# A change to a kernel

A Trainium2 kernel in Tile. Each change is traced through the code before it is run; then its result is given, and at the end why.

## The inputs

From the reference program:

~~~python
D_MODEL = 1024
BATCH = 1
SEQ = 1024
DEPTH = 1
N_NSA_HEADS = 8
N_KV_HEADS = 2
GQA_GROUP = N_NSA_HEADS // N_KV_HEADS
HEAD_DIM = 64
NSA_WIDTH = N_NSA_HEADS * HEAD_DIM
KV_WIDTH = N_KV_HEADS * HEAD_DIM
N_BRANCHES = 3
N_GATES = N_BRANCHES * N_NSA_HEADS
CMP_BLOCK = 32
CMP_STRIDE = 16
CMP_HIDDEN = 4 * HEAD_DIM
SLC_BLOCK = 64
SLC_TOPK = 16
N_LOCAL_BLOCKS = 2
WINDOW = 512
Q_BLOCK = 128
GMLP_WIDTH = D_MODEL - NSA_WIDTH
N_GMLP_GROUPS = 8
GMLP_GROUP_DIM = GMLP_WIDTH // N_GMLP_GROUPS
GMLP_CHUNK = 128
IN_WIDTH = NSA_WIDTH + 6 * KV_WIDTH + N_GATES + 2 * GMLP_WIDTH
D_FF = ((8 * D_MODEL + 3 * 256 - 1) // (3 * 256)) * 256
N_BUCKETS = 32
REL_MAX_DISTANCE = 128
RMS_EPS = 1e-6
LN_EPS = 1e-5
kernel_name = "nsa_gmlp_parallel_hybrid"
gather_blocks = jax.vmap(jax.vmap(lambda blocks, ix: blocks[ix]))
_drawn_inputs = setup_inputs
def setup_inputs(seed: int = 0) -> dict:
    key = jax.random.key(seed)
    ks = jax.random.split(key, 20)
    f32 = jnp.float32
    L = DEPTH
    def nrm(k, shape, scale):
        return jax.random.normal(k, shape, f32) * scale
    def gain(k, shape):
        return 1.0 + 0.05 * jax.random.normal(k, shape, f32)
    return {
        "x": nrm(ks[0], (BATCH, SEQ, D_MODEL), 1.0),
        "rel_bias": nrm(ks[1], (N_BUCKETS, N_NSA_HEADS), 0.5),
        "norm_mix_pre": gain(ks[2], (L, D_MODEL)),
        "norm_mix_post": gain(ks[3], (L, D_MODEL)),
        "norm_ffn_pre": gain(ks[4], (L, D_MODEL)),
        "norm_ffn_post": gain(ks[5], (L, D_MODEL)),
        "w_in": nrm(ks[6], (L, D_MODEL, IN_WIDTH), D_MODEL ** -0.5),
        "cmp_pos_k": nrm(ks[7], (L, CMP_BLOCK, HEAD_DIM), 0.1),
        "cmp_w1_k": nrm(ks[8], (L, CMP_BLOCK * HEAD_DIM, CMP_HIDDEN), (CMP_BLOCK * HEAD_DIM) ** -0.5),
        "cmp_w2_k": nrm(ks[9], (L, CMP_HIDDEN, HEAD_DIM), CMP_HIDDEN ** -0.5),
        "cmp_pos_v": nrm(ks[10], (L, CMP_BLOCK, HEAD_DIM), 0.1),
        "cmp_w1_v": nrm(ks[11], (L, CMP_BLOCK * HEAD_DIM, CMP_HIDDEN), (CMP_BLOCK * HEAD_DIM) ** -0.5),
        "cmp_w2_v": nrm(ks[12], (L, CMP_HIDDEN, HEAD_DIM), CMP_HIDDEN ** -0.5),
        "gmlp_ln_g": gain(ks[13], (L, GMLP_WIDTH)),
        "gmlp_ln_b": nrm(ks[14], (L, GMLP_WIDTH), 0.02),
        "gmlp_w_s": nrm(ks[15], (L, N_GMLP_GROUPS, GMLP_CHUNK, GMLP_CHUNK), GMLP_CHUNK ** -0.5),
        "gmlp_b_s": gain(ks[16], (L, N_GMLP_GROUPS, GMLP_CHUNK)),
        "w_out": nrm(ks[17], (L, D_MODEL, D_MODEL), D_MODEL ** -0.5),
        "w_gate_up": nrm(ks[18], (L, D_MODEL, 2 * D_FF), D_MODEL ** -0.5),
        "w_down": nrm(ks[19], (L, D_FF, D_MODEL), D_FF ** -0.5),
    }
def setup_inputs(seed=0):
    import zlib
    import numpy as np
    out = dict(_drawn_inputs(seed))
    spreads = {}
    factors = {'cmp_pos_k': 8.0, 'gmlp_ln_b': 6.888}
    for name, (base, spread) in spreads.items():
        noise = np.random.default_rng([zlib.crc32(name.encode()), seed]).standard_normal(out[name].shape)
        drawn = base * np.exp(spread * noise) if base else spread * noise
        out[name] = jnp.asarray(drawn.astype(out[name].dtype))
    for name, factor in factors.items():
        out[name] = (out[name] * factor).astype(out[name].dtype)
    return out
~~~

## The kernel

This version passes the check below. Parts that the changes do not touch are left out, as marked.

~~~python
from contextlib import ExitStack
import numpy as np
import concourse.bass as bass
import concourse.tile as tile
from concourse import mybir
from concourse._compat import with_exitstack
F32 = mybir.dt.float32
F32R = mybir.dt.float32r
BF16 = mybir.dt.bfloat16
AF = mybir.ActivationFunctionType
ALU = mybir.AluOpType
PSUM = bass.MemoryType.PSUM
DRAM = bass.MemoryType.DRAM
P = 128
S = 1024
D = 1024
NT = S // P
KD = D // P
H = 8
G = 2
R = 4
DH = 64
NCMP = 63
DFF = 2816
NF = DFF // P
BW = 272
BIG = 1.0e30
BIGI = 1.0e29
RMS_EPS = 1e-6
LN_EPS = 1e-5
C_Q, C_KC, C_VC, C_KS, C_VS, C_KW, C_VW, C_GATE, C_U, C_V = (
    0, 512, 640, 768, 896, 1024, 1152, 1280, 1304, 1816)
A_CHUNKS = {
# ... lines 34 to 60 left out
def trunk_kernel(ctx, tc, x, rel_bias, norm_mix_pre, norm_mix_post, norm_ffn_pre, norm_ffn_post, w_in,
# ... lines 62 to 67 left out
    def pool(name, bufs, side=None, **kw):
        if side is not None:
            kw["side"] = side
        g = tc.tile_pool(name=name, bufs=bufs, reuse_waits="tile", **kw)
        return g, g.__enter__()
    def close(g):
        if isinstance(g, Ring):
            for p, _ in g.stack[::-1]:
                close(p)
        else:
            g.__exit__(None, None, None)
    class Ring:
        def __init__(self, name, n, side=None, **kw):
            self.stack = [pool(f"{name}{i}", 1, side, **kw) for i in range(n)]
            self.pools = list(self.stack)
            self.turn = 0
        def tile(self, shape, dtype, name):
            p = self.pools[self.turn % len(self.pools)][1]
            self.turn += 1
            return p.tile(shape, dtype, name=name)
    const = ctx.enter_context(tc.tile_pool(name="const", bufs=1))
    small = ctx.enter_context(tc.tile_pool(name="small", bufs=4))
    rings = {}
    psp = {}
    dram = ctx.enter_context(tc.tile_pool(name="dram", bufs=1, space=DRAM))
    TAGS = {"a": 3, "t": 3, "p": 1, "w": 1}
    turns = {}
    def turn(key, tags):
        n = turns.get(key, 0)
        turns[key] = n + 1
        return bank(tags[n % len(tags)])
    def bank(tag):
        return psp[tag][1].tile([P, 512], F32, name="ps_" + tag)
    for tag in ("a", "w", "t", "p"):
        psp[tag] = pool("ps_" + tag, TAGS[tag], space=PSUM)
    for tag in ("whi", "wlo"):
        rings[tag] = Ring(tag, 8)
    state = {"dma": 0}
    def dma(out_, in_):
        state["dma"] ^= 1
        nc.sync.dma_start(out=out_, in_=in_)
    ident = const.tile([P, P], F32, name="ident")
    mhalf = const.tile([P, 1], F32, name="mhalf")
    nc.gpsimd.memset(mhalf, -0.5)
    act_warm = const.tile([P, 1], F32, name="act_warm")
    nc.scalar.activation(act_warm, mhalf, AF.Square)
    gates = const.tile([P, NT, 24], F32, name="gates")
    def fl(ap):
        return ap.bitcast(F32)
    def bcast_load(dst, vec, q=nc.scalar):
        n = vec.shape[0]
        src = bass.AP(tensor=vec.tensor, offset=vec.offset, ap=[[0, P], [1, n]])
        q.dma_start(out=dst, in_=src)
    def wload(src, raw=None, leng=None):
        shp = [P] + list(src.shape[1:])
        if raw is None:
            raw = state["raw"].tile([P, 1024], F32, name="raw")
        n = int(np.prod(shp[1:]))
        def view(t):
            v = t[:, :n]
            return v.rearrange("p (a b) -> p a b", b=shp[2]) if len(shp) == 3 else v
        dma(view(raw), src)
        hi = rings["whi"].tile([P, 1024], F32R, name="whi")
        lo = rings["wlo"].tile([P, 1024], F32R, name="wlo")
        nc.gpsimd.tensor_scalar(hi[:, :n], raw[:, :n], 1.0, 1.0, op0=ALU.mult, op1=ALU.mult)
        (leng or nc.vector).tensor_tensor(lo[:, :n], raw[:, :n], fl(hi[:, :n]), op=ALU.subtract)
        return view(hi), view(lo)
    def split(hi, lo, src, heng="act", leng="dve"):
        if heng == "act":
            nc.scalar.copy(hi, src)
        elif heng == "dve":
            nc.vector.tensor_copy(hi, src)
        else:
            nc.gpsimd.tensor_scalar(hi, src, 1.0, 1.0, op0=ALU.mult, op1=ALU.mult)
        e = nc.vector if leng == "dve" else nc.gpsimd
        e.tensor_tensor(lo, src, fl(hi), op=ALU.subtract)
    def rstd_of(ss, n, eps):
        ms = small.tile([P, 1], F32, name="ms")
        nc.vector.tensor_scalar(ms, ss, 1.0 / n, eps, op0=ALU.mult, op1=ALU.add)
        r = small.tile([P, 1], F32, name="rstd")
        nc.gpsimd.tensor_tensor(r, ms, mhalf, op=ALU.pow)
        return r
    def mm3(ps, sh, sl, mh, ml, first, last):
        nc.tensor.matmul(ps, sh, mh, start=first, stop=False)
        nc.tensor.matmul(ps, sh, ml, start=False, stop=False)
        nc.tensor.matmul(ps, sl, mh, start=False, stop=last)
    q_scr = dram.tile([H, DH, S], F32, name="q_scr")
    gm_scr = dram.tile([2, NT, P, 4, P], F32, name="gm_scr")
    h1_scr = dram.tile([NT, P, D], F32, name="h1_scr")
    h2_scr = [dram.tile([P, KD, 512], F32, name=f"h2_scr{half}") for half in range(2)]
    r_scr = dram.tile([H, 400], F32, name="r_scr")
    hid_scr = dram.tile([2, NF, P, 512], F32, name="hid_scr")
    s_scr = dram.tile([H, P, 400], F32, name="s_scr")
    w_in_v = w_in[0].rearrange("(k p) c -> p k c", p=P)
    g_xT, xh, xl = [], [], []
    for half in range(2):
        g_, xTp = pool(f"xTp{half}", 1, "left")
        g_xT.append(g_)
        xh.append(xTp.tile([P, KD, 512], F32R, name=f"xTh{half}"))
        xl.append(xTp.tile([P, KD, 512], F32R, name=f"xTl{half}"))
    def xT(t):
        ts = slice((t % 4) * P, (t % 4 + 1) * P)
        return xh[t // 4][:, :, ts], xl[t // 4][:, :, ts]
    g_raw, state["raw"] = pool("raw", 2, "left")
    g_gm, gmp = pool("gmp", 1, "right")
    BUF4 = 5
    def t4(name, dtype=F32):
        return gmp.tile([P, 1024], dtype, name=name, tag="t4", bufs=BUF4)
    zvh = gmp.tile([P, 4, 512], F32R, name="zvh")
    zvl = gmp.tile([P, 4, 512], F32R, name="zvl")
    gu = gmp.tile([P, 4, 512], F32, name="gu")
    wsh = gmp.tile([P, H, P], F32R, name="wsh")
    wsl = gmp.tile([P, H, P], F32R, name="wsl")
    lng = gmp.tile([P, 512], F32, name="lng")
    lnb = gmp.tile([P, 512], F32, name="lnb")
    bst = const.tile([P, H], F32, name="bst")
    gpre = gmp.tile([P, D], F32, name="gpre")
    def norm_transpose(xt, g_bc, evac, tmp_pool):
        ss = small.tile([P, 1], F32, name="ss")
        xs = tmp_pool()
        nc.scalar.activation(xs, xt, AF.Square, accum_out=ss)
        r = rstd_of(ss, D, RMS_EPS)
        for b in range(2):
            cs = slice(b * 512, (b + 1) * 512)
            nc.vector.scalar_tensor_tensor(xs[:, cs], xt[:, cs], r, g_bc[:, cs], op0=ALU.mult, op1=ALU.mult)
        for b in range(2):
            ps = bank("t")
            for c in range(4):
                nc.tensor.transpose(ps[:, c * P:(c + 1) * P], xs[:, (4 * b + c) * P:(4 * b + c + 1) * P], ident)
            evac(b, ps.rearrange("p (a b) -> p a b", b=P))
    def norm_in(t):
        tok = slice(t * P, (t + 1) * P)
        xt = t4("xt")
        dma(xt, x[tok, :])
        if t == 0:
            bcast_load(gpre, norm_mix_pre[0])
            nc.sync.dma_start(out=ident, in_=eye)
        dh, dl = xT(t)
        norm_transpose(xt, gpre, lambda b, ps: split(dh[:, 4 * b:4 * b + 4, :], dl[:, 4 * b:4 * b + 4, :], ps),
                       lambda: t4("xs"))
    norm_in(0)
    norm_in(1)
    def proj_weights(c0):
        ts = []
        for kk in range(4):
            h_, l_ = wload(w_in_v[:, 2 * kk:2 * kk + 2, c0:c0 + 512])
            ts += [(h_[:, i], l_[:, i]) for i in range(2)]
        return ts
    wv = proj_weights(C_V)
    wu = proj_weights(C_U)
    bcast_load(lng, gmlp_ln_g[0], nc.sync)
    bcast_load(lnb, gmlp_ln_b[0], nc.sync)
    gffn = const.tile([P, KD], F32, name="gffn")
    def prep_spatial():
        gn = const.tile([KD, P], F32, name="gffn_nat")
        nc.scalar.dma_start(out=gn, in_=norm_ffn_pre[0].rearrange("(k p) -> k p", p=P))
        ps = bank("t")
        nc.tensor.transpose(ps[:, :KD], gn, ident[:KD, :KD])
        nc.vector.tensor_copy(gffn, ps[:, :KD])
        wn = t4("ws_nat")
        wn_v = wn.rearrange("p (g s) -> p g s", s=P)
        nc.scalar.dma_start(out=wn_v, in_=gmlp_w_s[0].rearrange("g t s -> t g s"))
        nc.gpsimd.affine_select(out=wn_v, in_=wn_v, pattern=[[0, H], [-1, P]], compare_op=ALU.is_ge,
                                fill=0.0, base=0, channel_multiplier=1)
        for b in range(2):
            ps = bank("t")
            for c in range(4):
                nc.tensor.transpose(ps[:, c * P:(c + 1) * P], wn_v[:, 4 * b + c, :], ident)
            split(wsh[:, 4 * b:4 * b + 4, :], wsl[:, 4 * b:4 * b + 4, :], ps.rearrange("p (a b) -> p a b", b=P))
        bs_nat = const.tile([H, P], F32, name="bs_nat")
        nc.scalar.dma_start(out=bs_nat, in_=gmlp_b_s[0])
        ps = bank("t")
        nc.tensor.transpose(ps[:, :H], bs_nat, ident[:H, :H])
        nc.vector.tensor_copy(bst, ps[:, :H])
    for half in range(2):
        for n in range(4):
            t = half * 4 + n
            tok = slice(t * P, (t + 1) * P)
            if t + 2 < NT:
                norm_in(t + 2)
            ps = bank("a")
            for k in range(KD):
                mm3(ps, xT(t)[0][:, k, :], xT(t)[1][:, k, :], wv[k][0], wv[k][1], k == 0, k == KD - 1)
            tmp = t4("gv")
            gv, cv = tmp[:, :512], tmp[:, 512:]
            s1 = small.tile([P, 1], F32, name="s1")
            nc.scalar.activation(gv, ps, AF.Gelu_apprx_tanh, accum_out=s1)
            mean = small.tile([P, 1], F32, name="mean")
            nc.vector.tensor_scalar(mean, s1, 1.0 / 512, None, op0=ALU.mult)
            nc.vector.tensor_scalar(cv, gv, mean, None, op0=ALU.subtract)
            s2 = small.tile([P, 1], F32, name="s2")
            nc.scalar.activation(gv, cv, AF.Square, accum_out=s2)
            r = rstd_of(s2, 512, LN_EPS)
            nc.vector.scalar_tensor_tensor(gv, cv, r, lng, op0=ALU.mult, op1=ALU.mult)
            nc.gpsimd.tensor_tensor(gv, gv, lnb, op=ALU.add)
            split(zvh[:, n, :], zvl[:, n, :], gv)
            ps = bank("w")
            for k in range(KD):
                mm3(ps, xT(t)[0][:, k, :], xT(t)[1][:, k, :], wu[k][0], wu[k][1], k == 0, k == KD - 1)
            nc.scalar.activation(gu[:, n, :], ps, AF.Gelu_apprx_tanh)
        if half == 0:
            prep_spatial()
        for g in range(8):
            cs = slice(g * 64, (g + 1) * 64)
            ps = bank("a")
            mm3(ps[:, :256], wsh[:, g, :], wsl[:, g, :], zvh[:, :, cs], zvl[:, :, cs], True, True)
            nc.vector.scalar_tensor_tensor(gu[:, :, cs], ps[:, :256].rearrange("p (n d) -> p n d", d=64),
                                           bst[:, g:g + 1], gu[:, :, cs], op0=ALU.add, op1=ALU.mult)
        for n in range(4):
            t = half * 4 + n
            ps = bank("t")
            for c in range(4):
                nc.tensor.transpose(ps[:, c * P:(c + 1) * P], gu[:, n, c * P:(c + 1) * P], ident)
            gmt = t4("gmt", F32R)
            split(gmt[:, :512], gmt[:, 512:], ps)
            for hl in range(2):
                nc.sync.dma_start(out=gm_scr[hl, t], in_=fl(gmt[:, hl * 512:(hl + 1) * 512]).rearrange(
                    "p (a b) -> p a b", b=P))
    close(g_gm)
    g_u, up_ = pool("U", 1, "left")
    U = up_.tile([P, G, S], F32, name="U")
    g_k, kp = pool("kp", 1, "right")
    KL = 64 + 2 * S
    kt_ = [kp.tile([P, KL], F32R, name=f"kt{g}") for g in range(G)]
    vch = kp.tile([64, G, P], F32R, name="vch")
    g_cm, cmpool = pool("cmp", 1, "right")
    bh = cmpool.tile([P, 16, G, 64], F32R, name="bh")
    bl = cmpool.tile([P, 16, G, 64], F32R, name="bl")
    def proj_t(c0, evac):
        h_, l_ = wload(w_in_v[:, :, c0:c0 + P])
        for hf in range(2):
            ps = turn("proj", "aaaw")
            ts = slice(hf * 512, (hf + 1) * 512)
            for k in range(KD):
                mm3(ps, h_[:, k, :], l_[:, k, :], xh[hf][:, k, :], xl[hf][:, k, :], k == 0, k == KD - 1)
            evac(ps, hf)
    def evac_u(ps, hf):
        for g in range(G):
            src = ps[64 * g:64 * g + 64, :]
            nc.scalar.copy(U[0:64, g, hf * 512:(hf + 1) * 512], src)
            if hf == 0:
                nc.vector.tensor_copy(U[64:128, g, 0:511], src[:, 1:512])
            else:
                nc.vector.tensor_copy(U[64:128, g, 511:1023], src)
    def evac_k(base):
        def f(ps, hf):
            for g in range(G):
                src = ps[64 * g:64 * g + 64, :]
                cs = slice(base + hf * 512, base + (hf + 1) * 512)
                nc.scalar.copy(kt_[g][0:64, cs], src)
                nc.vector.tensor_tensor(kt_[g][64:128, cs], src, fl(kt_[g][0:64, cs]), op=ALU.subtract)
        return f
    def compress(w1, w2, pos, which):
        pn = cmpool.tile([16, P], F32, name="pos_nat", bufs=2)
        nc.scalar.dma_start(out=pn, in_=pos[0].rearrange("(kt jj) d -> kt (jj d)", jj=2))
        ps = bank("t")
        nc.tensor.transpose(ps[:, :16], pn, ident[:16, :16])
        posT = cmpool.tile([P, 16], F32, name="posT", bufs=2)
# ... lines 326 to 335 left out
        ps = bank("p")
# ... lines 337 to 342 left out
        hid = cmpool.tile([P, 256], F32, name="chid", bufs=1)
        nc.scalar.activation(hid, ps[:, :256], AF.Gelu_apprx_tanh)
        ps = bank("t")
        for c in range(2):
            nc.tensor.transpose(ps[:, c * P:(c + 1) * P], hid[:, c * P:(c + 1) * P], ident)
        hT = cmpool.tile([P, 2, 2, P], F32R, name="chidT", bufs=1)
        split(hT[:, 0], hT[:, 1], ps[:, :256].rearrange("p (a b) -> p a b", b=P))
        w2r = cmpool.tile([P, 2, DH], F32, name="w2r", bufs=1)
        nc.scalar.dma_start(out=w2r, in_=w2[0].rearrange("(k p) d -> p k d", p=P))
        w2s = cmpool.tile([P, 2, 2, DH], F32R, name="w2s", bufs=1)
        split(w2s[:, 0], w2s[:, 1], w2r)
        ps = bank("p")
# ... lines 355 to 376 left out
    vt = vp.tile([P, NT, 2, G, P], F32R, name="vt")
    B = vp.tile([P, H, BW], F32, name="B")
    C = vp.tile([P, H, P], F32, name="C")
    MW = vp.tile([P, P], F32, name="MW")
    nc.scalar.dma_start(out=MW, in_=window_edge)
    g_bp, bp = pool("bp", 1, "right")
    tab = bp.tile([32, H], F32, name="tab")
    nc.scalar.dma_start(out=tab, in_=rel_bias)
    esb = bp.tile([32, 400], F32, name="esb")
    nc.scalar.dma_start(out=esb, in_=bucket_sel)
    mrow = bp.tile([H, 400], F32, name="mrow")
    nc.scalar.dma_start(out=mrow, in_=causal_row)
    ps = bank("p")
# ... lines 390 to 401 left out
    def evac_q(m):
        def f(ps, hf):
            qs = qp.tile([P, 512], F32, name="qs")
            nc.scalar.mul(qs, ps, -0.125)
            nc.sync.dma_start(out=q_scr[2 * m:2 * m + 2, :, hf * 512:(hf + 1) * 512].rearrange("h d t -> (h d) t"),
                              in_=qs)
        return f
# ... lines 409 to 411 left out
    for k0, k1 in ((0, 3), (3, 6), (6, 8)):
        n = (k1 - k0) * 280
        raw = state["raw"].tile([P, 1024], F32, name="raw")
        whi = rings["whi"].tile([P, 1024], F32R, name="whi")
        wlo = rings["wlo"].tile([P, 1024], F32R, name="wlo")
# ... lines 417 to 423 left out
        ps = turn("vproj", "wpt")
        for k in range(KD):
            mm3(ps[:, :280], xT(t)[0][:, k, :], xT(t)[1][:, k, :], vw[k][0], vw[k][1], k == 0, k == KD - 1)
        src = ps[:, :256].rearrange("p (a d) -> p a d", d=DH)
        dst = vt[:, t].rearrange("p b g c -> p (b g) c")
# ... lines 429 to 437 left out
    for g_ in reversed(g_xT):
        close(g_)
    g_at = []
    at = {}
# ... lines 442 to 447 left out
        g_, at[nm] = pool("at_" + nm, 1, "left")
        g_at.append(g_)
    bc = {}
    def load_bc():
        bc["post"] = at["late"].tile([P, D], F32, name="gpost")
        bcast_load(bc["post"], norm_mix_post[0])
    def load_q(i, g, pr):
        qr = at["q"].tile([P, 2, P], F32, name="qr", bufs=2)
        h0 = g * R + 2 * pr
        for dup in range(2):
            nc.sync.dma_start(out=qr[64 * dup:64 * dup + 64],
                              in_=q_scr[h0:h0 + 2, :, i * P:(i + 1) * P].rearrange("h d t -> d h t"))
        qt = at["q"].tile([P, 2, 2, P], F32R, name="qt", bufs=4)
        split(qt[:, 0], qt[:, 1], qr, "pool", "pool")
        return qt
    TILES = [7, 6, 5, 4, 3, 2, 1, 0]
# ... lines 464 to 469 left out
    def load_wo(n):
        for k in range(len(wo), min(KD, len(wo) + n)):
            raw = at["late"].tile([P, D], F32, name="wo_raw", tag="xt" if k % 2 else "h1", bufs=1)
            wo.append(wload(w_out_v[:, k, :], raw, WOE))
    wout_args = {}
    HP = 100
    OPJ = (1, 0)
    WO0, WO1, WON, WOE = 1, 5, 2, nc.gpsimd
    PRE = (1, 1)
    def output_proj(i):
# ... lines 480 to 482 left out
        gmh = at["late"].tile([P, 2, 4, P], F32R, name="gmh", bufs=1)
        for hl in range(2):
            nc.gpsimd.dma_start(out=gmh[:, hl], in_=gm_scr[hl, i])
        xt = at["late"].tile([P, D], F32, name="xt", tag="xt", bufs=1)
        nc.sync.dma_start(out=xt, in_=x[i * P:(i + 1) * P, :])
        s2 = small.tile([P, 2], F32, name="s2o")
        h1 = at["late"].tile([P, D], F32, name="h1", tag="h1", bufs=1)
        for nh in range(2):
# ... lines 491 to 498 left out
        ss = small.tile([P, 1], F32, name="ss")
        nc.vector.tensor_tensor(ss, s2[:, 0:1], s2[:, 1:2], op=ALU.add)
        r = rstd_of(ss, D, RMS_EPS)
        for nh in range(2):
            cs = slice(nh * 512, (nh + 1) * 512)
            nc.vector.scalar_tensor_tensor(h1[:, cs], h1[:, cs], r, bc["post"][:, cs], op0=ALU.mult, op1=ALU.mult)
# ... lines 505 to 507 left out
    def pre_ffn(i, h1, xt):
        ss = small.tile([P, 1], F32, name="ss")
        nc.scalar.activation(xt, h1, AF.Square, accum_out=ss)
        r = rstd_of(ss, D, RMS_EPS)
        nc.scalar.activation(xt, h1, AF.Copy, scale=r)
        for b in range(2):
# ... lines 514 to 516 left out
            tl = at["late"].tile([P, 4, P], F32, name="h2s", bufs=2)
# ... lines 518 to 520 left out
    for ti, i in enumerate(TILES):
# ... lines 522 to 524 left out
        mixh = at["mix"].tile([P, 4, P], F32R, name="mixh", bufs=2)
        mixl = at["mix"].tile([P, 4, P], F32R, name="mixl", bufs=2)
        for g in range(G):
            for pr in range(2):
# ... lines 529 to 539 left out
                sums = small.tile([P, 2, 3], F32, name="sums")
                with tc.high_priority(HP):
                    for hh in range(2):
                        r = pr * 2 + hh
                        h = g * R + r
                        L = at["L"].tile([P, 64 + S + 640], F32, "L")
                        pts.append(L)
                        mm = small.tile([P, 8], F32, name="mm", bufs=6)
                        def logits(c0, c1):
                            ps = bank("a")
                            w = max(256, c1 - c0)
                            nc.tensor.matmul(ps[:, :w], qt[:, 0, hh, :], kt_[g][:, c0:c0 + w], start=True, stop=False)
                            nc.tensor.matmul(ps[:, :w], qt[:, 1, hh, :], kt_[g][:, c0:c0 + w], start=False, stop=True)
                            return ps
                        def biased(dst, src, b, init, col):
                            nc.vector.tensor_tensor_reduce(dst, src, b, scale=1.0, scalar=init, op0=ALU.add, op1=ALU.min,
                                                           accum_out=mm[:, col:col + 1])
                        def plain(dst, src, init, col):
                            nc.vector.tensor_scalar(dst, src, 1.0, init, op0=ALU.mult, op1=ALU.min,
                                                    accum_out=mm[:, col:col + 1])
# ... lines 560 to 597 left out
                wts = small.tile([P, 2, 3], F32, name="wts")
# ... lines 599 to 611 left out
                for gi, grp in enumerate(groups):
# ... lines 613 to 619 left out
                    ph = at["pt"].tile([P, 512], F32R, name="ph", bufs=3)
                    pl = at["pt"].tile([P, 512], F32R, name="pl", bufs=3)
# ... lines 622 to 627 left out
                tmp = at["o"].tile([64, 256], F32, name="otmp", bufs=1)
                nc.scalar.copy(tmp, pv[64:128, :256])
                os_ = at["o"].tile([P, P], F32, name="os", bufs=1)
                for hh in range(2):
                    nc.vector.tensor_tensor(os_[64 * hh:64 * hh + 64, :], pv[0:64, hh * P:(hh + 1) * P],
                                            tmp[:, hh * P:(hh + 1) * P], op=ALU.add)
                split(mixh[:, g * 2 + pr, :], mixl[:, g * 2 + pr, :], os_)
        wout_args[i] = (mixh, mixl)
    pre_ffn(TILES[-1], *output_proj(TILES[-1]))
    for g_ in reversed(g_at):
        close(g_)
    close(g_v)
    close(g_k)
    close(rings["wlo"])
    close(rings["whi"])
    fbanks = None
    def acc_bank():
        if fbanks is None:
            return turn("plain", "awap")
        return fbanks.tile([P, 512], F32, name="fb")
    HK = KD // 2
    PF_T1, PF_T2, PF_T3, PF_T4 = 2, 2, 2, 2
    g_b = []
    bps = {}
    for tag in ("r1t4", "b22", "b12t3", "t1", "t2", "b11", "b21"):
        g_, bps[tag] = pool("ffn_" + tag, 1, "right")
        g_b.append(g_)
    def btile(tag, dtype=F32R):
        return bps[tag].tile([P, 2, HK, 512], dtype, name="b_" + tag, tag=tag)
    opp = Ring("ffn_ops", 12, "left")
    g_rw, rwp = pool("ffn_raw", 3, "left")
    g_sl, slp = pool("ffn_sil", 5, "left")
    g_x0, x0p = pool("ffn_x0", 1, "left")
    def bsplit(dst, src, k, pool_from=HK):
        split(dst[:, 0, k], dst[:, 1, k], src, "act", "dve" if k < pool_from else "pool")
    def h2_load(dst, half):
        for a in range(2):
            for kq in range(2):
                k = a * HK + 2 * kq
                nc.sync.dma_start(out=dst[:, a, 2 * kq:2 * kq + 2], in_=h2_scr[half][:, k:k + 2, :])
    raw1 = btile("r1t4", F32)
    h2_load(raw1, 1)
    b12 = btile("b12t3")
    b22 = btile("b22")
    wgu = w_gate_up[0].rearrange("(k p) c -> p k c", p=P)
    def load_w(r, m, fp, a):
        c0 = m * DFF + fp * 256
        nc.sync.dma_start(out=r, in_=wgu[:, a * HK:(a + 1) * HK, c0:c0 + 256])
    def load_pair(m, fp):
        rs = []
        for a in range(2):
            rs.append(rwp.tile([P, HK, 256], F32, name="wraw"))
            load_w(rs[a], m, fp, a)
        return rs
    def operand(src, o=None, heng="act", leng="dve"):
        if o is None:
            o = opp.tile([P, 2, HK, P], F32R, name="op")
        split(o[:, 0], o[:, 1], src, heng, leng)
        return o
    def product(ps, a, b):
        for k in range(HK):
            mm3(ps, a[:, 0, k], a[:, 1, k], b[:, 0, k], b[:, 1, k], k == 0, k == HK - 1)
    def hid_out(f, half, sil):
        nc.sync.dma_start(out=hid_scr[half, f], in_=sil)
    praw = bps["b11"].tile([P, 2, 2, HK, 256], F32, name="plain_raw", tag="b11")
    pop = bps["t1"].tile([P, 4, 2, HK, P], F32R, name="plain_op", tag="t1")
    plain = {}
    for m in range(2):
        for a in range(2):
            load_w(praw[:, m, a], m, 0, a)
    for j in range(2):
        for m in range(2):
            plain[m, j] = [operand(praw[:, m, a, :, j * P:(j + 1) * P], pop[:, 2 * m + a] if j == 0 else None)
                           for a in range(2)]
    for a, dst in enumerate((b12, b22)):
        for k in range(HK):
            bsplit(dst, raw1[:, a, k], k)
    def plain_pass(half, blo, bhi):
        for j in range(2):
            sil = slp.tile([P, 512], F32, name="sil")
            for m in range(2):
                ps = acc_bank()
                for k in range(KD):
                    a, b = plain[m, j][k // HK], (blo, bhi)[k // HK]
                    kk = k % HK
                    mm3(ps, a[:, 0, kk], a[:, 1, kk], b[:, 0, kk], b[:, 1, kk], k == 0, k == KD - 1)
                if m == 0:
                    nc.scalar.activation(sil, ps, AF.Silu)
                else:
                    nc.vector.tensor_tensor(sil, ps, sil, op=ALU.mult)
            hid_out(j, half, sil)
    plain_pass(1, b12, b22)
    for tag in ("p", "t", "w", "a"):
        close(psp[tag][0])
    fbanks = Ring("fb", 8, space=PSUM)
    raw0 = x0p.tile([P, 2, HK, 512], F32, name="raw0")
    h2_load(raw0, 0)
    b11 = btile("b11")
    b21 = btile("b21")
    for a, dst in enumerate((b11, b21)):
        for k in range(HK):
            bsplit(dst, raw0[:, a, k], k)
    plain_pass(0, b11, b21)
    def sub_all(dst, x_, y_):
        for k in range(HK):
            nc.vector.tensor_tensor(dst[:, k], x_[:, k], y_[:, k], op=ALU.subtract)
    sub_all(raw0[:, 0], raw1[:, 0], raw0[:, 0])
    sub_all(raw1[:, 0], raw1[:, 1], raw1[:, 0])
    sub_all(raw1[:, 1], raw1[:, 1], raw0[:, 0])
    t2 = btile("t2")
    for k in range(HK):
        bsplit(t2, raw1[:, 1, k], k, PF_T2)
    t1 = btile("t1")
    for k in range(HK):
        bsplit(t1, raw0[:, 0, k], k, PF_T1)
    t3 = btile("b12t3")
    for k in range(HK):
        bsplit(t3, raw1[:, 0, k], k, PF_T3)
    sub_all(raw0[:, 1], raw0[:, 1], raw1[:, 1])
    t4_ = btile("r1t4")
    for k in range(HK):
        bsplit(t4_, raw0[:, 1, k], k, PF_T4)
    close(g_x0)
    g_s, sp_ = pool("ffn_s", 4, "left")
    g_c, cp_ = pool("ffn_c", 7, "left")
    def prep_pair(m, fp):
        lo, hi = load_pair(m, fp)
        a11, a21 = lo[:, :, :P], lo[:, :, P:]
        a12, a22 = hi[:, :, :P], hi[:, :, P:]
        def comb(x_, y_, op):
            s_ = sp_.tile([P, HK, P], F32, name="s")
            nc.vector.tensor_tensor(s_, x_, y_, op=op)
            return s_
        o = {1: operand(a11)}
        s1 = comb(a21, a22, ALU.add)
        s2 = comb(s1, a11, ALU.subtract)
        o[6] = operand(s2)
        s3 = comb(a11, a21, ALU.subtract)
        o[7] = operand(s3)
        o[5] = operand(s1)
        o[2] = operand(a12)
        s4 = comb(a12, s2, ALU.subtract)
        o[3] = operand(s4)
        o[4] = operand(a22)
        return o
    sils = {}
    def run_pair(m, fp, o):
        f0 = 2 * fp
        def cc():
            return cp_.tile([P, 512], F32, name="cc")
        def add(dst, ps, y_):
            nc.vector.tensor_tensor(dst, ps, y_, op=ALU.add)
        def bank_of(j, b):
            ps = acc_bank()
            product(ps, o[j], b)
            return ps
        p = bank_of(1, b11)
        c1, u2 = cc(), cc()
        nc.scalar.copy(c1, p)
        p = bank_of(6, t2)
        add(u2, p, c1)
        p7 = bank_of(7, t3)
        u3 = cc()
        add(u3, p7, u2)
        p5 = bank_of(5, t1)
        c22 = cc()
        add(c22, p5, u3)
        add(u2, p5, u2)
        done(m, f0 + 1, 1, c22)
        p = bank_of(2, b21)
        add(c1, p, c1)
        done(m, f0, 0, c1)
        p = bank_of(3, b22)
        add(u2, p, u2)
        done(m, f0, 1, u2)
        p = bank_of(4, t4_)
        add(u3, p, u3)
        done(m, f0 + 1, 0, u3)
    def done(m, f, half, src):
        if m == 0:
            sils[f, half] = slp.tile([P, 512], F32, name="sil")
            nc.scalar.activation(sils[f, half], src, AF.Silu)
        else:
            sil = sils.pop((f, half))
            nc.vector.tensor_tensor(sil, src, sil, op=ALU.mult)
            hid_out(f, half, sil)
    units = [(m, fp) for fp in range(1, NF // 2) for m in range(2)]
    ops_ = prep_pair(*units[0])
    for n, u in enumerate(units):
        nxt = prep_pair(*units[n + 1]) if n + 1 < len(units) else None
        run_pair(*u, ops_)
        ops_ = nxt
    for g_ in [g_c, g_s, g_sl, g_rw]:
        close(g_)
    close(opp)
    for g_ in g_b[::-1]:
        close(g_)
    RES = 3
    g_wd = [pool(f"wd_raw{a}", 1, "left") for a in range(NF)]
    wd_slot = [0, 1, 2, 3, 4, 12, 13, 14, 18, 5, 6, 7, 8, 9, 10, 11, 15, 16, 17, 19, 20, 21]
    g_h1, h1p = pool("f2_h1", 5, "left")
    g_d, dp_ = pool("f2_ops", 1, "left")
    g_h, hp_ = pool("f2_y", 1, "right")
    wdr = [None] * NF
    def load_f2(half, f):
        if half == 0:
            wdr[f] = g_wd[wd_slot[f]][1].tile([P, D], F32, name="wdr")
            nc.sync.dma_start(out=wdr[f], in_=w_down[0][f * P:(f + 1) * P, :])
        hr = dp_.tile([P, 512], F32, name="hidr", bufs=3)
        nc.sync.dma_start(out=hr, in_=hid_scr[half, f])
        ho = dp_.tile([P, 2, 512], F32R, name="hido", bufs=5)
        split(ho[:, 0], ho[:, 1], hr)
        wo_ = dp_.tile([P, 2, D], F32R, name="wdo", bufs=4)
        split(wo_[:, 0], wo_[:, 1], wdr[f], "pool", "dve")
        return ho, wo_
    def f2_mm(ps, o, t, nh, first, last):
        ho, wo_ = o
        ts = slice(t * P, (t + 1) * P)
        cs = slice(nh * 512, (nh + 1) * 512)
        mm3(ps, ho[:, 0, ts], ho[:, 1, ts], wo_[:, 0, cs], wo_[:, 1, cs], first, last)
    def finish(tg, accs, h1r, gfp):
        sq = small.tile([P, 2], F32, name="sqf")
        y = hp_.tile([P, D], F32, name="y", bufs=3)
        for nh in range(2):
            cs = slice(nh * 512, (nh + 1) * 512)
            jk = hp_.tile([P, 512], BF16, name="jk", bufs=2)
            nc.scalar.activation(jk, accs[nh], AF.Square, accum_out=sq[:, nh:nh + 1])
            nc.vector.tensor_tensor(y[:, cs], accs[nh], gfp[:, cs], op=ALU.mult)
        ss = small.tile([P, 1], F32, name="ss")
        nc.vector.tensor_tensor(ss, sq[:, 0:1], sq[:, 1:2], op=ALU.add)
        r = rstd_of(ss, D, RMS_EPS)
        for nh in range(2):
            cs = slice(nh * 512, (nh + 1) * 512)
            nc.vector.scalar_tensor_tensor(y[:, cs], y[:, cs], r, h1r[:, cs], op0=ALU.mult, op1=ALU.add)
            (nc.sync if nh == 0 else nc.scalar).dma_start(out=out[tg * P:(tg + 1) * P, cs], in_=y[:, cs])
    for half in range(2):
        accs = [[acc_bank() for _ in range(2)] for _ in range(4)]
        os2 = [load_f2(half, f) for f in range(2)]
        for f in range(NF - RES):
            o = os2.pop(0)
            os2.append(load_f2(half, f + 2))
            for t in range(4):
                for nh in range(2):
                    f2_mm(accs[t][nh], o, t, nh, f == 0, False)
        os2.append(load_f2(half, NF - 1))
        h1r = []
        if half == 0:
            gfp = hp_.tile([P, D], F32, name="gfp")
            bcast_load(gfp, norm_ffn_post[0])
        for t in range(4):
            h1r.append(h1p.tile([P, D], F32, name="h1r"))
            nc.sync.dma_start(out=h1r[t], in_=h1_scr[half * 4 + t])
        for t in range(4):
            for nh in range(2):
                for j in range(RES):
                    f2_mm(accs[t][nh], os2[j], t, nh, False, j == RES - 1)
            finish(half * 4 + t, accs[t], h1r[t], gfp)
    for g_ in [g_h, g_d, g_h1] + [g_ for g_, _ in g_wd[::-1]]:
        close(g_)
    close(fbanks)
_INS = ["x", "rel_bias", "norm_mix_pre", "norm_mix_post", "norm_ffn_pre", "norm_ffn_post", "w_in",
        "cmp_pos_k", "cmp_w1_k", "cmp_w2_k", "cmp_pos_v", "cmp_w1_v", "cmp_w2_v",
        "gmlp_ln_g", "gmlp_ln_b", "gmlp_w_s", "gmlp_b_s", "w_out", "w_gate_up", "w_down"]
def kernel(**inputs):
    import concourse.bacc as _bacc
    import concourse.tile as _tile
    from concourse.bass_utils import run_bass_kernel_spmd as _run
    nc = _bacc.Bacc("TRN2", target_bir_lowering=False, num_devices=1)
    arrays, args = {}, []
    feeds = [(n, np.ascontiguousarray(inputs[n])) for n in _INS] + list(shape_constants().items())
    for name, a in feeds:
        arrays[f"in_{name}_dram"] = a
        args.append(nc.dram_tensor(f"in_{name}_dram", a.shape, mybir.dt.from_np(a.dtype), kind="ExternalInput").ap())
    args.append(nc.dram_tensor("out_0_dram", (1, S, D), F32, kind="ExternalOutput").ap())
    with _tile.TileContext(nc, schedule_with_timeline_sim=True) as tc:
        trunk_kernel(tc, *args)
    r = _run(nc, [arrays], core_ids=[0])
    return r.results[0]["out_0_dram"]
~~~

## The check

Each version is built for the chip and then run in the instruction-level simulator with its race detector on. The run must end, and the outputs must be finite and agree with the reference within bounds. A version can fail by a data race, a semaphore race, a deadlock, NaN or inf, wrong values, a read of memory that it has not written, or a refusal by the build. The simulator fills memory that was never written with NaN and refuses most reads of bytes that still belong to an earlier tile. Tile gives a tile its slot at its first write; tiles of one tag take their slots in the order in which the code first writes them, while other ready work may be reordered; a deadlock over slots is found when the kernel is built. The race detector takes semaphore waits and drains, with what follows from them, as order. Queue order serves between TensorE's matmuls and transposes, except in the row-tile case below; on another engine it does not order a compute instruction's write after an earlier compute instruction's read, whatever the distance. It also counts as data races, when nothing orders them, two engines on one PSUM bank and 32-partition quadrant, reads included; two matmuls from different row tiles of one tiling mode into one bank and quadrant; and two Pool instructions in which different Q7 cores both read or both write the same 16 partitions, the cores being counted from each operand's start partition. A wait on an engine's compute instruction covers its earlier compute instructions. Most reads of SBUF or PSUM bytes last written under another tensor's name are refused, padding included.

## Change 1, to the kernel above

~~~diff
--- before.py
+++ after.py
@@ -156,7 +156,7 @@
     h1_scr = dram.tile([NT, P, D], F32, name="h1_scr")
     h2_scr = [dram.tile([P, KD, 512], F32, name=f"h2_scr{half}") for half in range(2)]
     r_scr = dram.tile([H, 400], F32, name="r_scr")
-    hid_scr = dram.tile([2, NF, P, 512], F32, name="hid_scr")
+    hid_scr = dram.tile([7, NF // 2, P, 512], F32, name="hid_scr")
     s_scr = dram.tile([H, P, 400], F32, name="s_scr")
     w_in_v = w_in[0].rearrange("(k p) c -> p k c", p=P)
     g_xT, xh, xl = [], [], []
@@ -219,7 +219,8 @@
     bcast_load(lnb, gmlp_ln_b[0], nc.sync)
     gffn = const.tile([P, KD], F32, name="gffn")
     def prep_spatial():
-        gn = const.tile([KD, P], F32, name="gffn_nat")
+        nat = t4("nat")
+        gn, bs_nat = nat[:KD, :P], nat[:H, P:2 * P]
         nc.scalar.dma_start(out=gn, in_=norm_ffn_pre[0].rearrange("(k p) -> k p", p=P))
         ps = bank("t")
         nc.tensor.transpose(ps[:, :KD], gn, ident[:KD, :KD])
@@ -234,7 +235,6 @@
             for c in range(4):
                 nc.tensor.transpose(ps[:, c * P:(c + 1) * P], wn_v[:, 4 * b + c, :], ident)
             split(wsh[:, 4 * b:4 * b + 4, :], wsl[:, 4 * b:4 * b + 4, :], ps.rearrange("p (a b) -> p a b", b=P))
-        bs_nat = const.tile([H, P], F32, name="bs_nat")
         nc.scalar.dma_start(out=bs_nat, in_=gmlp_b_s[0])
         ps = bank("t")
         nc.tensor.transpose(ps[:, :H], bs_nat, ident[:H, :H])
@@ -687,8 +687,28 @@
     def product(ps, a, b):
         for k in range(HK):
             mm3(ps, a[:, 0, k], a[:, 1, k], b[:, 0, k], b[:, 1, k], k == 0, k == HK - 1)
-    def hid_out(f, half, sil):
-        nc.sync.dma_start(out=hid_scr[half, f], in_=sil)
+    hids = {}
+    def hid_out(j, fp, src):
+        nc.sync.dma_start(out=hid_scr[j - 1, fp], in_=src)
+    def hid_done(f, half, sil):
+        fp, k = f // 2, f % 2
+        hids[fp, half, k] = sil
+        if (half, k) != (1, 0):
+            hid_out({(0, 0): 1, (0, 1): 2, (1, 1): 4}[half, k], fp, sil)
+    def hid_sums(fp, part):
+        a11, a12, a21, a22 = (hids.get((fp, half, k)) for half in range(2) for k in range(2))
+        def comb(x_, y_, op, dst=None):
+            if dst is None:
+                dst = cc()
+            nc.gpsimd.tensor_tensor(dst, x_, y_, op=op)
+            return dst
+        if part == 0:
+            hid_out(7, fp, comb(a11, a21, ALU.subtract))
+            hid_out(5, fp, comb(a21, a22, ALU.add, a21))
+            hids[fp] = comb(a21, a11, ALU.subtract)
+            hid_out(6, fp, hids[fp])
+        else:
+            hid_out(3, fp, comb(a12, hids[fp], ALU.subtract))
     praw = bps["b11"].tile([P, 2, 2, HK, 256], F32, name="plain_raw", tag="b11")
     pop = bps["t1"].tile([P, 4, 2, HK, P], F32R, name="plain_op", tag="t1")
     plain = {}
@@ -715,7 +735,7 @@
                     nc.scalar.activation(sil, ps, AF.Silu)
                 else:
                     nc.vector.tensor_tensor(sil, ps, sil, op=ALU.mult)
-            hid_out(j, half, sil)
+            hid_done(j, half, sil)
     plain_pass(1, b12, b22)
     for tag in ("p", "t", "w", "a"):
         close(psp[tag][0])
@@ -750,6 +770,10 @@
     close(g_x0)
     g_s, sp_ = pool("ffn_s", 4, "left")
     g_c, cp_ = pool("ffn_c", 7, "left")
+    def cc():
+        return cp_.tile([P, 512], F32, name="cc")
+    hid_sums(0, 0)
+    hid_sums(0, 1)
     def prep_pair(m, fp):
         lo, hi = load_pair(m, fp)
         a11, a21 = lo[:, :, :P], lo[:, :, P:]
@@ -773,8 +797,6 @@
     sils = {}
     def run_pair(m, fp, o):
         f0 = 2 * fp
-        def cc():
-            return cp_.tile([P, 512], F32, name="cc")
         def add(dst, ps, y_):
             nc.vector.tensor_tensor(dst, ps, y_, op=ALU.add)
         def bank_of(j, b):
@@ -800,9 +822,13 @@
         p = bank_of(3, b22)
         add(u2, p, u2)
         done(m, f0, 1, u2)
+        if m == 1:
+            hid_sums(fp, 0)
         p = bank_of(4, t4_)
         add(u3, p, u3)
         done(m, f0 + 1, 0, u3)
+        if m == 1:
+            hid_sums(fp, 1)
     def done(m, f, half, src):
         if m == 0:
             sils[f, half] = slp.tile([P, 512], F32, name="sil")
@@ -810,7 +836,7 @@
         else:
             sil = sils.pop((f, half))
             nc.vector.tensor_tensor(sil, src, sil, op=ALU.mult)
-            hid_out(f, half, sil)
+            hid_done(f, half, sil)
     units = [(m, fp) for fp in range(1, NF // 2) for m in range(2)]
     ops_ = prep_pair(*units[0])
     for n, u in enumerate(units):
@@ -822,67 +848,139 @@
     close(opp)
     for g_ in g_b[::-1]:
         close(g_)
-    RES = 3
-    g_wd = [pool(f"wd_raw{a}", 1, "left") for a in range(NF)]
-    wd_slot = [0, 1, 2, 3, 4, 12, 13, 14, 18, 5, 6, 7, 8, 9, 10, 11, 15, 16, 17, 19, 20, 21]
-    g_h1, h1p = pool("f2_h1", 5, "left")
+    NP = NF // 2
+    ROUNDS = ((1, 2), (6, 5), (7, 4), (3,))
+    RES = (2, 2, 2, 5)
+    g_wd = [pool(f"wd_raw{a}", 1, "left") for a in range(2 * NF)]
+    wd_slot = [0, 1, 2, 3, 4, 5, 6, 7, 8, 9, 24, 25, 26, 27, 28, 29, 36, 37, 10, 11, 12, 13, 14, 15, 16, 17, 18, 19, 20, 21, 22, 23, 30, 31, 32, 33, 34, 35, 38, 39, 40, 41, 42, 43]
+    g_h1, h1p = pool("f2_h1", 4, "left")
     g_d, dp_ = pool("f2_ops", 1, "left")
-    g_h, hp_ = pool("f2_y", 1, "right")
-    wdr = [None] * NF
-    def load_f2(half, f):
-        if half == 0:
-            wdr[f] = g_wd[wd_slot[f]][1].tile([P, D], F32, name="wdr")
-            nc.sync.dma_start(out=wdr[f], in_=w_down[0][f * P:(f + 1) * P, :])
-        hr = dp_.tile([P, 512], F32, name="hidr", bufs=3)
-        nc.sync.dma_start(out=hr, in_=hid_scr[half, f])
-        ho = dp_.tile([P, 2, 512], F32R, name="hido", bufs=5)
-        split(ho[:, 0], ho[:, 1], hr)
-        wo_ = dp_.tile([P, 2, D], F32R, name="wdo", bufs=4)
-        split(wo_[:, 0], wo_[:, 1], wdr[f], "pool", "dve")
-        return ho, wo_
-    def f2_mm(ps, o, t, nh, first, last):
-        ho, wo_ = o
+    g_g, gp_ = pool("f2_g", 1, "right")
+    g_y, yp = pool("f2_y", 16, "right")
+    wdr = {}
+    def wd_load(f, ch):
+        wdr[f, ch] = g_wd[wd_slot[len(wdr)]][1].tile([P, 512], F32, name="wdr")
+        nc.sync.dma_start(out=wdr[f, ch], in_=w_down[0][f * P:(f + 1) * P, ch * 512:(ch + 1) * 512])
+    def down_operands(r, fp):
+        if r < 2:
+            for k in range(2):
+                wd_load(2 * fp + k, r)
+        def comb(x_, y_, op, dst=None):
+            if dst is None:
+                dst = dp_.tile([P, 512], F32, name="tt", bufs=3)
+            nc.vector.tensor_tensor(dst, x_, y_, op=op)
+            return dst
+        b11, b21 = wdr[2 * fp, 0], wdr[2 * fp + 1, 0]
+        if r == 0:
+            srcs = (b11, b21)
+        else:
+            b12, b22 = wdr[2 * fp, 1], wdr[2 * fp + 1, 1]
+            if r == 1:
+                t1 = comb(b12, b11, ALU.subtract)
+                srcs = (comb(b22, t1, ALU.subtract), t1)
+            elif r == 2:
+                t3 = comb(b22, b12, ALU.subtract)
+                t4 = comb(t3, b11, ALU.add)
+                srcs = (t3, comb(b21, t4, ALU.subtract, t4))
+            else:
+                srcs = (b22,)
+        o = []
+        for j, src in zip(ROUNDS[r], srcs):
+            hr = dp_.tile([P, 512], F32, name="hidr", bufs=4)
+            nc.sync.dma_start(out=hr, in_=hid_scr[j - 1, fp])
+            ho = dp_.tile([P, 2, 512], F32R, name="hido", bufs=6)
+            split(ho[:, 0], ho[:, 1], hr)
+            bo = dp_.tile([P, 2, 512], F32R, name="wdo", bufs=6)
+            split(bo[:, 0], bo[:, 1], src, "pool", "dve")
+            o.append((ho, bo))
+        return o
+    def down_mm(ps, o, t, first, last):
+        ho, bo = o
         ts = slice(t * P, (t + 1) * P)
-        cs = slice(nh * 512, (nh + 1) * 512)
-        mm3(ps, ho[:, 0, ts], ho[:, 1, ts], wo_[:, 0, cs], wo_[:, 1, cs], first, last)
-    def finish(tg, accs, h1r, gfp):
-        sq = small.tile([P, 2], F32, name="sqf")
-        y = hp_.tile([P, D], F32, name="y", bufs=3)
-        for nh in range(2):
-            cs = slice(nh * 512, (nh + 1) * 512)
-            jk = hp_.tile([P, 512], BF16, name="jk", bufs=2)
-            nc.scalar.activation(jk, accs[nh], AF.Square, accum_out=sq[:, nh:nh + 1])
-            nc.vector.tensor_tensor(y[:, cs], accs[nh], gfp[:, cs], op=ALU.mult)
+        mm3(ps, ho[:, 0, ts], ho[:, 1, ts], bo[:, 0], bo[:, 1], first, last)
+    def yt():
+        return yp.tile([P, 512], F32, name="yt")
+    def add(dst, ps, y_):
+        nc.vector.tensor_tensor(dst, ps, y_, op=ALU.add)
+    sqs = {}
+    def post(tg, ch, y_):
+        if tg not in sqs:
+            sqs[tg] = small.tile([P, 2], F32, name="sqf", bufs=8)
+        jk = gp_.tile([P, 512], BF16, name="jk", bufs=2)
+        nc.scalar.activation(jk, y_, AF.Square, accum_out=sqs[tg][:, ch:ch + 1])
+        nc.gpsimd.tensor_tensor(y_, y_, gfp[:, ch * 512:(ch + 1) * 512], op=ALU.mult)
+    def finish(tg, ys, h1r):
+        sq = sqs.pop(tg)
         ss = small.tile([P, 1], F32, name="ss")
         nc.vector.tensor_tensor(ss, sq[:, 0:1], sq[:, 1:2], op=ALU.add)
         r = rstd_of(ss, D, RMS_EPS)
-        for nh in range(2):
-            cs = slice(nh * 512, (nh + 1) * 512)
-            nc.vector.scalar_tensor_tensor(y[:, cs], y[:, cs], r, h1r[:, cs], op0=ALU.mult, op1=ALU.add)
-            (nc.sync if nh == 0 else nc.scalar).dma_start(out=out[tg * P:(tg + 1) * P, cs], in_=y[:, cs])
-    for half in range(2):
-        accs = [[acc_bank() for _ in range(2)] for _ in range(4)]
-        os2 = [load_f2(half, f) for f in range(2)]
-        for f in range(NF - RES):
-            o = os2.pop(0)
-            os2.append(load_f2(half, f + 2))
+        for ch in range(2):
+            cs = slice(ch * 512, (ch + 1) * 512)
+            nc.vector.scalar_tensor_tensor(ys[ch], ys[ch], r, h1r[:, cs], op0=ALU.mult, op1=ALU.add)
+            (nc.sync if ch == 0 else nc.scalar).dma_start(out=out[tg * P:(tg + 1) * P, cs], in_=ys[ch])
+    c1, c11, u2, vv, c22 = ([None] * 4 for _ in range(5))
+    def evac(r, t, ps):
+        if r == 0:
+            c1[t], c11[t] = yt(), yt()
+            nc.scalar.copy(c1[t], ps[0])
+            add(c11[t], ps[1], c1[t])
+        elif r == 1:
+            u2[t], vv[t] = c1[t], yt()
+            add(u2[t], ps[0], u2[t])
+            add(vv[t], ps[1], u2[t])
+        elif r == 2:
+            c22[t] = yt()
+            add(c22[t], ps[0], vv[t])
+            add(u2[t], ps[0], u2[t])
+            add(u2[t], ps[1], u2[t])
+            post(4 + t, 1, c22[t])
+            post(4 + t, 0, u2[t])
+            finish(4 + t, (u2[t], c22[t]), h1r[4 + t])
+        else:
+            add(vv[t], ps[0], vv[t])
+            post(t, 1, vv[t])
+            finish(t, (c11[t], vv[t]), h1r[t])
+    h1r = {}
+    def load_h1(tg):
+        h1r[tg] = h1p.tile([P, D], F32, name="h1r")
+        nc.sync.dma_start(out=h1r[tg], in_=h1_scr[tg])
+    steps = [(r, fp) for r in range(4) for fp in range(NP)]
+    ops_ = {}
+    AHEAD = 2
+    def fetch(n):
+        if n < len(steps) and n not in ops_:
+            ops_[n] = down_operands(*steps[n])
+    for n in range(AHEAD):
+        fetch(n)
+    for r, prods in enumerate(ROUNDS):
+        acc = [[acc_bank() for _ in prods] for t in range(4)]
+        if r == 1:
+            gfp = gp_.tile([P, D], F32, name="gfp")
+            bcast_load(gfp, norm_ffn_post[0], nc.sync)
+        if r >= 2:
             for t in range(4):
-                for nh in range(2):
-                    f2_mm(accs[t][nh], o, t, nh, f == 0, False)
-        os2.append(load_f2(half, NF - 1))
-        h1r = []
-        if half == 0:
-            gfp = hp_.tile([P, D], F32, name="gfp")
-            bcast_load(gfp, norm_ffn_post[0])
+                load_h1(4 * (3 - r) + t)
+        if r == 2:
+            for t in range(4):
+                post(t, 0, c11[t])
+        main = NP - RES[r]
+        for fp in range(main):
+            n = r * NP + fp
+            fetch(n + AHEAD)
+            for t in range(4):
+                for j in range(len(prods)):
+                    down_mm(acc[t][j], ops_[n][j], t, fp == 0, False)
+            del ops_[n]
+        for fp in range(main, NP):
+            fetch(r * NP + fp)
+        for k in range(AHEAD):
+            fetch((r + 1) * NP + k)
         for t in range(4):
-            h1r.append(h1p.tile([P, D], F32, name="h1r"))
-            nc.sync.dma_start(out=h1r[t], in_=h1_scr[half * 4 + t])
-        for t in range(4):
-            for nh in range(2):
-                for j in range(RES):
-                    f2_mm(accs[t][nh], os2[j], t, nh, False, j == RES - 1)
-            finish(half * 4 + t, accs[t], h1r[t], gfp)
-    for g_ in [g_h, g_d, g_h1] + [g_ for g_, _ in g_wd[::-1]]:
+            for j in range(len(prods)):
+                for fp in range(main, NP):
+                    down_mm(acc[t][j], ops_[r * NP + fp][j], t, False, fp == NP - 1)
+            evac(r, t, acc[t])
+    for g_ in [g_y, g_g, g_d, g_h1] + [g_ for g_, _ in g_wd[::-1]]:
         close(g_)
     close(fbanks)
 _INS = ["x", "rel_bias", "norm_mix_pre", "norm_mix_post", "norm_ffn_pre", "norm_ffn_post", "w_in",
~~~

### Trace

1. Hunks, in order.
   - `hid_scr` becomes `[7, NF // 2, P, 512]`.
   - `prep_spatial` takes `gn` and `bs_nat` from one `t4("nat")` tile (tag t4, 5 slots) instead of two `const` tiles.
   - `hid_out` is re-indexed. `hid_done` and `hid_sums` are new and use `sil` tiles (5 slots) and `cc` tiles (7 slots) on Pool.
   - `cc` moves outward. `hid_sums` calls are added after the plain pass and inside `run_pair`.
   - The down projection is rewritten: 44 `wd_raw` pools, tags tt 3, hidr 4, hido 6, wdo 6, h1r 4, yt 16, jk 2, gfp 1, sqf 8, and PSUM ring `fb` of 8.

2. `nat`. The DMAs write `nat[:8, :128]` and `nat[:8, 128:256]`, and the transposes read exactly those regions. `bst` and `gffn` copies follow. Live t4 tiles here are `nat` and `wn`, two of five; both are released by transposes inside `prep_spatial`, before any later t4 tile is needed. No unwritten row is read.

3. Is every `hid_scr[j-1, fp]` written before it is read? `hid_done` writes j=1 for (0,0), 2 for (0,1), 4 for (1,1); `hid_sums` writes 7, 5, 6, 3. For fp=0, `plain_pass(1)` gives f=0,1 of half 1 and `plain_pass(0)` gives half 0; then come `hid_sums(0, 0)` and `hid_sums(0, 1)`. For fp=1 and fp=10, `run_pair` with m=1 calls done in the order (f0+1,1)=a22, (f0,0)=a11, (f0,1)=a21, then part 0 (needs exactly those three), then (f0+1,0)=a12, then part 1. All 7 × 11 slabs are written. They are tiles of the dram pool, so Tile orders the reading DMA after the writing one.

4. In-place sum. `comb(a21, a22, ALU.add, a21)` overwrites a21 after Pool's `a11 - a21` read it. Could that be an unordered write after a read? Both accesses are on tracked tiles, and Tile generates the semaphores. a21 has no raw `hid_out` in flight, because (1,0) is excluded. Then `a21 - a11` is S1 − A11 = S2, and `a12 - hids[fp]` is S4. Values: S1, S2, S3, S4 correct. All operands lie in SBUF, as Pool requires.

5. Slots of `sil` and `cc`. After the plain pass four `sil` tiles are live. A pair has four; with m=1 they live until `hid_sums`, emitted before the next fp's first `sil`, which takes slot five; the sixth waits only for earlier-coded Pool work and DMAs. Per m=1 pair the `cc` tiles are c1, u2, u3, c22, S3, S2, S4: seven of seven. Each is freed by work that does not wait for a `cc` of a later pair.

6. Algebra of the down part, with B by f parity and column half. Round 0: P1 = A11·B11, P2 = A12·B21. Round 1: `t1` = B12 − B11, `b22 - t1` = T2, order (6, 5) matches `(T2, t1)`. Round 2: t3 = B22 − B12, `t3 + b11` = T2, `b21 - t4` = −T4, order (7, 4). Round 3: S4·B22. Evacuation: c1 = P1, c11 = P1+P2; u2 = P1+P6, vv = u2+P5; c22 = P7+vv; u2 gains P7 and −P4, giving C21; vv gains P3, giving C12. Output rows: `4 + t` for C21 and C22, `t` for C11 and C12. All four blocks agree with the product.

7. Weight slots. `wd_slot` runs 0–9, 24–29, 36–37, 10–23, 30–35, 38–43: 10+6+2+14+6+6 = 44 distinct entries. `len(wdr)` is evaluated before insertion of each key, since the right side of the assignment runs first: 0 for the first, 43 for the last. ch 1 is loaded in round 1, before rounds 2 and 3 read it.

8. Operand slots. Main trip n=0: steps 0, 1, 2 are live, 6 hido and 6 wdo. Trip n=8 fetches step 10. Then 9 and 10 hold four slots and the next round's first step takes two; its second step needs two more. Does that close a cycle? Its first write waits for the matmuls of step 9, coded later. Those matmuls read operands already written and accumulate into banks already opened in this round, so TensorE needs nothing from the blocked splits, nor from `evac` (eight separate banks). The splits merely start late. Round 2 to 3 needs 4+2 = 6. Round 3: `main` = 6, and steps 6–10 hold five of six. `fetch(44)` is refused by `n < len(steps)`.

9. tt: two per step, three slots. A fourth waits for earlier splits, which at worst wait for those same matmuls. hidr drains through its splits likewise. Those of the steps prefetched at a round's end do not feed TensorE's current round, so no cycle forms there either.

10. Accumulators and results. yt: 8 in round 0, 4 in round 1, 4 in round 2, 16 in all. sqf: tg 0–3 at the start of round 2, then 4–7, eight of eight, and both columns are written before `finish`. h1r: 4–7 in round 2, then 0–3 after `finish(4 + t)`, coded earlier. `gfp` is loaded in round 1, before the first `post` in round 2. PSUM: `start` only on the first product of fp 0, one group per bank; the Trainium skill says `first_mm` clears the bank's bits, and no two groups share a bank. Readers wait on the tile.

11. Space in the final phase, bytes per partition. wd 44·2048 = 90112; h1r 16384; f2_ops 6144+8192+24576+24576 = 63488; f2_g 2048+4096 = 6144; yt 32768. Sum 208896. Printed const: ident 512, gates 768, and four small ones at 32 B each, 1408. Printed small: nine tags ·4·32 = 1152, mm 192, sqf 256, 1600. Total 211904. The Trainium skill's SBUF page leaves about 208 KiB after the descriptor scratch, so about 900 B remain. The two removed const tiles freed 1024 B. Unprinted small or const tiles could eat into this; those lines are left out, so the margin is narrow but positive on what is printed.

12. Names. `cc` is defined before the first `hid_sums` call. Inside `run_pair`, `c1`, `u2`, `c22` and `add` are its own locals; in `down_operands`, `t4` is local. Closing order is g_y, g_g on the right and g_d, g_h1, wd reversed on the left, each last opened first.

13. Weighing. No fault is established. The riskiest new access is the in-place write of a21 with its DMA to `hid_scr[4, fp]`, closed by tile tracking and by the exclusion `(half, k) != (1, 0)`. The remaining doubt is the space, about 900 B, then the second prefetched step at a round's end. The forecast is that the version passes.

Verdict before the run: it passes the check (chance of passing: 79 in 100).

### Result

The version passed the check.

## Why change 1 passed

A near version deadlocked:

~~~text
DeadlockException: Deadlock detected!
Tile h1r_12503 (needed by I-12504, InstDMACopy from kernel.py::946) is waiting for a slot of tag 'h1r' (without tag= or offset=, a tile's tag is its name) of pool 'f2_h1' (bufs=4); all of that tag's slots are held by h1r_11922, h1r_11924, h1r_11926, h1r_11928.
Tile sqf_12383 (needed by I-12385, InstActivation from kernel.py::910) is waiting for a slot of tag 'sqf' (without tag= or offset=, a tile's tag is its name) of pool 'small' (bufs=4); all of that tag's slots are held by sqf_11930, sqf_11934, sqf_11938, sqf_11942.
If the tiles on a line above must be live at the same time, raise bufs= for their tag or give some of them another tag.
[cut]
~~~

From that version to this one:

~~~diff
--- before.py
+++ after.py
@@ -220,5 +220,6 @@
     gffn = const.tile([P, KD], F32, name="gffn")
     def prep_spatial():
-        gn = const.tile([KD, P], F32, name="gffn_nat")
+        nat = t4("nat")
+        gn, bs_nat = nat[:KD, :P], nat[:H, P:2 * P]
         nc.scalar.dma_start(out=gn, in_=norm_ffn_pre[0].rearrange("(k p) -> k p", p=P))
         ps = bank("t")
@@ -235,5 +236,4 @@
                 nc.tensor.transpose(ps[:, c * P:(c + 1) * P], wn_v[:, 4 * b + c, :], ident)
             split(wsh[:, 4 * b:4 * b + 4, :], wsl[:, 4 * b:4 * b + 4, :], ps.rearrange("p (a b) -> p a b", b=P))
-        bs_nat = const.tile([H, P], F32, name="bs_nat")
         nc.scalar.dma_start(out=bs_nat, in_=gmlp_b_s[0])
         ps = bank("t")
@@ -906,5 +906,5 @@
     def post(tg, ch, y_):
         if tg not in sqs:
-            sqs[tg] = small.tile([P, 2], F32, name="sqf")
+            sqs[tg] = small.tile([P, 2], F32, name="sqf", bufs=8)
         jk = gp_.tile([P, 512], BF16, name="jk", bufs=2)
         nc.scalar.activation(jk, y_, AF.Square, accum_out=sqs[tg][:, ch:ch + 1])
~~~

The deciding place is the slot count of `sqf`. At the start of round 2, `post(t, 0, c11[t])` takes four tiles, tg 0 to 3. They stay live until `finish(t, ...)` in round 3, which also needs column 1 from `post(t, 1, vv[t])`. Meanwhile round 2's `post(4 + t, 1, c22[t])` needs four more, each freed by its own `finish(4 + t, ...)`, so at least five slots are needed and at most eight are held. `bufs=8` on `sqf` covers the most.

The near version left `sqf` to the pool's `bufs=4`. Its message names an `sqf` tile wanted by an InstActivation with all four slots held, and an `h1r` tile wanted by a DMA with all four held. The code gives the circle, likely in these terms. The fifth `sqf` waits for a round-3 `finish`, which needs `h1r` 0 to 3. Those need the slots of 4 to 7, and only `finish(4 + t, ...)`, itself waiting for the fifth `sqf`, frees them.

With eight slots `finish(4 + t, ...)` runs, frees `h1r`, and round 3 proceeds. The deciding rule, that a tile takes a free slot of its tag at first write, is Tile's, as the message shows. The old kernel allocated and consumed `sqf` inside one `finish`, so four sufficed.

On a chip. No chip run of this version is shown, and a pass in the simulator leaves that open.

The trace in hindsight. Step 10 decided it: "eight of eight" for `sqf`, with `h1r` 0 to 3 following `finish(4 + t)`. A false statement, in step 9: "tt: two per step". That holds in rounds 1 and 2 only; rounds 0 and 3 make none, so its closing is unaffected. Step 13 named the a21 write as riskiest, while the near run shows the slots of `sqf` were.

The sum of step 11 recounts to 211904, with about 900 B left; unprinted tiles could have eaten into that, as it said. The result settles both doubts of step 13, space and the second prefetched step, for build and simulator.

To carry over. When a change splits a per-token-tile statistic across rounds, so that it is allocated in one and consumed in a later one, count every tile of its tag live at once against `bufs`, and follow which other tags its consumer frees.
